# Rework of a GLU kernel's SBUF plan: three input-sized slots, groups of four rows per partition, and products packed into the group's own input slot

A Trainium2 kernel in Tile, reviewed for correctness before it was run.

## The reference

~~~python
import numpy as np
def setup_inputs():
    return {
        "x": np.random.randn(8192, 8192).astype(np.float32),
    }
def reference(x: np.ndarray) -> np.ndarray:
    a, b = np.split(x, 2, axis=-1)
    return a * (1 / (1 + np.exp(-b)))
import numpy as _np_drawn
_drawn = setup_inputs
def setup_inputs():
    _np_drawn.random.seed(32211537)
    return _drawn()
~~~

## The kernel before

This version passed the check below.

~~~python
from contextlib import ExitStack
import concourse.bass as bass
import concourse.tile as tile
from concourse import mybir
from concourse._compat import with_exitstack
P = 128
R = 2
SLOTS = 2
class _Count:
    def __init__(self, ctx, nc, name):
        self.sem = ctx.enter_context(nc.semaphore(name))
        self.value = 0
    def raised_by(self, ins, by):
        ins.then_inc(self.sem, by)
        self.value += by
        return self.value
def _plan(n_tiles):
    whole = [(0, 8)]
    fourths = [(0, 2), (2, 4), (4, 6), (6, 8)]
    loads = [whole] * n_tiles
    works = [whole] * n_tiles
    stores = [whole] * n_tiles
    works[0] = fourths
    works[n_tiles - 1] = fourths
    stores[n_tiles - 1] = fourths
    return loads, works, stores
def _glu(ctx, nc, x, out):
    fp32 = mybir.dt.float32
    SIG = mybir.ActivationFunctionType.Sigmoid
    n_rows, n_cols = x.shape
    half = n_cols // 2
    n_tiles = n_rows // (P * R)
    x_t = x.rearrange("(n p r) m -> n p (r m)", p=P, r=R)
    out_t = out.rearrange("(n p r) m -> n p (r m)", p=P, r=R)
    loads, works, stores = _plan(n_tiles)
    def sbuf(name, cols):
        return ctx.enter_context(nc.sbuf_tensor(name, [P, cols], fp32)).ap()
    xs = [sbuf(f"x_sb{k}", R * n_cols) for k in range(SLOTS)]
    os = [sbuf(f"o_sb{k}", R * half) for k in range(SLOTS)]
    count = lambda name: _Count(ctx, nc, name)
    sig_done, mul_done, left = count("sig"), count("mul"), count("left")
    loaded = [[count(f"loaded{k}_{j}") for j in range(1)] for k in range(SLOTS)]
    stored = [[count(f"stored{k}_{j}") for j in range(4)] for k in range(SLOTS)]
    def meet(a, b):
        return a[0] < b[1] and b[0] < a[1]
    load_at, mul_at, store_at = {}, {}, {}
    def wait(engine, ins, needs):
        for c, v in needs[:-1]:
            engine.wait_ge(c.sem, v)
        i = ins()
        if needs:
            c, v = needs[-1]
            i._wait_ge(c.sem, v)
        return i
    def load(i):
        for j, (lo, hi) in enumerate(loads[i]):
            free = [mul_at[i - SLOTS, k] for k, w in enumerate(works[i - SLOTS]) if meet(w, (lo, hi))] if i >= SLOTS else []
            c = slice(lo * n_cols // 4, hi * n_cols // 4)
            ins = wait(
                nc.sync,
                lambda: nc.sync.dma_start(out=xs[i % SLOTS][:, c], in_=x_t[i][:, c]),
                [(mul_done, max(free))] if free else [],
            )
            count = loaded[i % SLOTS][j]
            load_at[i, j] = (count, count.raised_by(ins, 16))
    def store(i, j):
        lo, hi = stores[i][j]
        done = max(mul_at[i, k] for k, w in enumerate(works[i]) if meet(w, (lo, hi)))
        c = slice(lo * half // 4, hi * half // 4)
        ins = wait(
            nc.scalar,
            lambda: nc.scalar.dma_start(out=out_t[i][:, c], in_=os[i % SLOTS][:, c]),
            [(mul_done, done)],
        )
        count = stored[i % SLOTS][j]
        store_at[i, j] = (count, count.raised_by(ins, 16))
    def work(i, k):
        lo, hi = works[i][k]
        rows = xs[i % SLOTS].rearrange("p (r h m) -> p r h m", r=R, h=2)
        packed = os[i % SLOTS].rearrange("p (r m) -> p r m", r=R)
        if hi - lo == 8:
            r, c = slice(0, R), slice(0, half)
        else:
            r = slice(lo // 4, lo // 4 + 1)
            c = slice(lo % 4 * half // 4, (lo % 4 + hi - lo) * half // 4)
        b = rows[:, r, 1, c]
        landed = [load_at[i, j] for j, s in enumerate(loads[i]) if meet(s, (lo, hi))]
        sig = wait(nc.scalar, lambda: nc.scalar.activation(out=b, in_=b, func=SIG), landed)
        at = sig_done.raised_by(sig, 1)
        gone = [store_at[i - SLOTS, j] for j, s in enumerate(stores[i - SLOTS]) if meet(s, (lo, hi))] if i >= SLOTS else []
        mul = wait(
            nc.vector,
            lambda: nc.vector.tensor_mul(out=packed[:, r, c], in0=rows[:, r, 0, c], in1=b),
            gone + [(sig_done, at)],
        )
        mul_at[i, k] = mul_done.raised_by(mul, 1)
    load(0)
    load(1)
    for i in range(n_tiles):
        due = 0
        behind = 1 if i == n_tiles - 1 else 0
        for k in range(len(works[i])):
            work(i, k)
            ready = works[i][k - behind][1] if k >= behind else 0
            if k < len(works[i]) - 1:
                while due < len(stores[i]) and stores[i][due][1] <= ready:
                    store(i, due)
                    due += 1
        if i + SLOTS < n_tiles:
            load(i + SLOTS)
        while due < len(stores[i]):
            store(i, due)
            due += 1
    for engine in (nc.sync, nc.scalar):
        left.raised_by(engine.drain(), 1)
    last = store_at[n_tiles - 1, len(stores[n_tiles - 1]) - 1][0]
    used = [c for slot in loaded + stored for c in slot] + [sig_done, mul_done, left]
    for c in used:
        if c is not last and c.value:
            nc.gpsimd.wait_ge(c.sem, c.value)
    nums = sorted(c.sem.num for c in used)
    lo = nums[0]
    for n in sorted([last.sem.num, nums[-1] + 1]):
        if n > lo:
            nc.gpsimd.sem_clear(range(lo, n))
        lo = n + 1
    final = nc.sync.wait_ge(last.sem, last.value).ins
    back = mybir.SyncUpdate(
        sync_type="semaphore",
        id=last.sem.num,
        ant_name=final.sync_info.on_wait[0].ant_name,
        update_mode="sem-sub-imm",
        update_value=last.value,
        update_reg=None,
    )
    block = nc.main_func.blocks[-1].instructions
    block[len(block) - 1] = mybir.InstEventSemaphore(
        name=nc.get_next_instruction_name(),
        engine=mybir.EngineType.SP,
        debug=final.debug,
        sync_info=mybir.SyncInfo(on_wait=list(final.sync_info.on_wait), on_update=[back]),
    )
def _arrange(nc, made):
    SP = mybir.EngineType.SP
    entry, block = nc.main_func.blocks[0].instructions, nc.main_func.blocks[-1].instructions
    mine = list(block)[made:]
    load = next(i for i in mine if i.engine == SP and i.opcode == "DMACopy")
    mine.remove(load)
    block[:] = mine
    where = next(k for k, i in enumerate(entry) if i.engine == SP and i.opcode == "Drain")
    entry.insert(where, load)
@with_exitstack
def kernel_body(
    ctx: ExitStack,
    tc: tile.TileContext,
    x: bass.AP,
    out: bass.AP,
):
    nc = tc.nc
    tc.close()
    tc.compile()
    made = len(nc.main_func.blocks[-1].instructions)
    _glu(ctx, nc, x, out)
    _arrange(nc, made)
_INS = ['x']
_OUTS = [((8192, 4096), 'float32')]
def kernel(**inputs):
    import numpy as _np
    import concourse.bacc as _bacc
    import concourse.tile as _tile
    from concourse import mybir as _mybir
    from concourse.bass_utils import run_bass_kernel_spmd as _run
    nc = _bacc.Bacc("TRN2", target_bir_lowering=False, num_devices=1)
    arrays, args = {}, []
    for name in _INS:
        a = _np.ascontiguousarray(inputs[name])
        if a.dtype.kind in "iu":
            a = a.astype(_np.int64)
        arrays[f"in_{name}_dram"] = a
        args.append(nc.dram_tensor(f"in_{name}_dram", a.shape, _mybir.dt.from_np(a.dtype), kind="ExternalInput").ap())
    for i, (shape, dtype) in enumerate(_OUTS):
        dt = _mybir.dt.from_np(_np.dtype(dtype))
        args.append(nc.dram_tensor(f"out_{i}_dram", shape, dt, kind="ExternalOutput").ap())
    with _tile.TileContext(nc) as tc:
        kernel_body(tc, *args)
    r = _run(nc, [arrays], core_ids=[0])
    got = tuple(r.results[0][f"out_{i}_dram"] for i in range(len(_OUTS)))
    return got[0]
~~~

## The change

The kernel computes `a * sigmoid(b)` over an 8192 by 8192 input with hand-placed semaphores. It drops the separate output buffers and keeps three 64 KiB slots per partition. Each group of 512 rows is loaded as two halves, and all its products are packed into the slot of the first half, over inputs already consumed. One 64 KiB-per-partition store then replaces two smaller ones for most groups, while the first and last groups are split finer to shorten the ramp and the tail.

~~~diff
--- before.py
+++ after.py
@@ -4,117 +4,105 @@
 from concourse import mybir
 from concourse._compat import with_exitstack
 P = 128
 R = 2
-SLOTS = 2
+H = 2
 class _Count:
     def __init__(self, ctx, nc, name):
         self.sem = ctx.enter_context(nc.semaphore(name))
         self.value = 0
     def raised_by(self, ins, by):
         ins.then_inc(self.sem, by)
         self.value += by
         return self.value
-def _plan(n_tiles):
-    whole = [(0, 8)]
-    fourths = [(0, 2), (2, 4), (4, 6), (6, 8)]
-    loads = [whole] * n_tiles
-    works = [whole] * n_tiles
-    stores = [whole] * n_tiles
-    works[0] = fourths
-    works[n_tiles - 1] = fourths
-    stores[n_tiles - 1] = fourths
-    return loads, works, stores
 def _glu(ctx, nc, x, out):
     fp32 = mybir.dt.float32
     SIG = mybir.ActivationFunctionType.Sigmoid
     n_rows, n_cols = x.shape
     half = n_cols // 2
-    n_tiles = n_rows // (P * R)
-    x_t = x.rearrange("(n p r) m -> n p (r m)", p=P, r=R)
-    out_t = out.rearrange("(n p r) m -> n p (r m)", p=P, r=R)
-    loads, works, stores = _plan(n_tiles)
-    def sbuf(name, cols):
-        return ctx.enter_context(nc.sbuf_tensor(name, [P, cols], fp32)).ap()
-    xs = [sbuf(f"x_sb{k}", R * n_cols) for k in range(SLOTS)]
-    os = [sbuf(f"o_sb{k}", R * half) for k in range(SLOTS)]
+    quarter = half // 2
+    n_groups = n_rows // (P * R * H)
+    x_t = x.rearrange("(g p h r) m -> g h p (r m)", p=P, h=H, r=R)
+    out_t = out.rearrange("(g p q) m -> g p (q m)", p=P, q=H * R)
+    slots = [ctx.enter_context(nc.sbuf_tensor(f"x_sb{k}", [P, R * n_cols], fp32)).ap() for k in range(3)]
     count = lambda name: _Count(ctx, nc, name)
     sig_done, mul_done, left = count("sig"), count("mul"), count("left")
-    loaded = [[count(f"loaded{k}_{j}") for j in range(1)] for k in range(SLOTS)]
-    stored = [[count(f"stored{k}_{j}") for j in range(4)] for k in range(SLOTS)]
-    def meet(a, b):
-        return a[0] < b[1] and b[0] < a[1]
-    load_at, mul_at, store_at = {}, {}, {}
+    loaded = [[count(f"loaded{k}_{j}") for j in range(2)] for k in range(3)]
+    stored = [[count(f"stored{k}_{j}") for j in range(6)] for k in range(2)]
+    def slot(g, h):
+        return 1 if h else 2 * (g % 2)
     def wait(engine, ins, needs):
         for c, v in needs[:-1]:
             engine.wait_ge(c.sem, v)
         i = ins()
         if needs:
             c, v = needs[-1]
             i._wait_ge(c.sem, v)
         return i
-    def load(i):
-        for j, (lo, hi) in enumerate(loads[i]):
-            free = [mul_at[i - SLOTS, k] for k, w in enumerate(works[i - SLOTS]) if meet(w, (lo, hi))] if i >= SLOTS else []
-            c = slice(lo * n_cols // 4, hi * n_cols // 4)
+    load_at, mul_at, store_at = {}, {}, {}
+    def load(g, h, needs=(), parts=1):
+        width = R * n_cols // parts
+        for j in range(parts):
+            c = slice(j * width, (j + 1) * width)
             ins = wait(
                 nc.sync,
-                lambda: nc.sync.dma_start(out=xs[i % SLOTS][:, c], in_=x_t[i][:, c]),
-                [(mul_done, max(free))] if free else [],
+                lambda: nc.sync.dma_start(out=slots[slot(g, h)][:, c], in_=x_t[g, h][:, c]),
+                list(needs),
             )
-            count = loaded[i % SLOTS][j]
-            load_at[i, j] = (count, count.raised_by(ins, 16))
-    def store(i, j):
-        lo, hi = stores[i][j]
-        done = max(mul_at[i, k] for k, w in enumerate(works[i]) if meet(w, (lo, hi)))
-        c = slice(lo * half // 4, hi * half // 4)
+            by = loaded[slot(g, h)][j]
+            at = (by, by.raised_by(ins, 16))
+            for r in range(R) if parts == 1 else [j]:
+                load_at[g, h, r] = at
+    def work(g, h, k):
+        r, c = k // 2, k % 2 * quarter
+        rows = slots[slot(g, h)]
+        a = rows[:, r * n_cols + c : r * n_cols + c + quarter]
+        b = rows[:, r * n_cols + half + c : r * n_cols + half + c + quarter]
+        to = (h * R + r) * half + c
+        sig = wait(nc.scalar, lambda: nc.scalar.activation(out=b, in_=b, func=SIG), [load_at[g, h, r]])
+        at = sig_done.raised_by(sig, 1)
+        mul = wait(
+            nc.vector,
+            lambda: nc.vector.tensor_mul(out=slots[slot(g, 0)][:, to : to + quarter], in0=a, in1=b),
+            [(sig_done, at)],
+        )
+        mul_at[g, h, k] = mul_done.raised_by(mul, 1)
+    def store(g, lo, hi, done):
+        c = slice(lo * quarter, hi * quarter)
         ins = wait(
             nc.scalar,
-            lambda: nc.scalar.dma_start(out=out_t[i][:, c], in_=os[i % SLOTS][:, c]),
+            lambda: nc.scalar.dma_start(out=out_t[g][:, c], in_=slots[slot(g, 0)][:, c]),
             [(mul_done, done)],
         )
-        count = stored[i % SLOTS][j]
-        store_at[i, j] = (count, count.raised_by(ins, 16))
-    def work(i, k):
-        lo, hi = works[i][k]
-        rows = xs[i % SLOTS].rearrange("p (r h m) -> p r h m", r=R, h=2)
-        packed = os[i % SLOTS].rearrange("p (r m) -> p r m", r=R)
-        if hi - lo == 8:
-            r, c = slice(0, R), slice(0, half)
-        else:
-            r = slice(lo // 4, lo // 4 + 1)
-            c = slice(lo % 4 * half // 4, (lo % 4 + hi - lo) * half // 4)
-        b = rows[:, r, 1, c]
-        landed = [load_at[i, j] for j, s in enumerate(loads[i]) if meet(s, (lo, hi))]
-        sig = wait(nc.scalar, lambda: nc.scalar.activation(out=b, in_=b, func=SIG), landed)
-        at = sig_done.raised_by(sig, 1)
-        gone = [store_at[i - SLOTS, j] for j, s in enumerate(stores[i - SLOTS]) if meet(s, (lo, hi))] if i >= SLOTS else []
-        mul = wait(
-            nc.vector,
-            lambda: nc.vector.tensor_mul(out=packed[:, r, c], in0=rows[:, r, 0, c], in1=b),
-            gone + [(sig_done, at)],
-        )
-        mul_at[i, k] = mul_done.raised_by(mul, 1)
-    load(0)
-    load(1)
-    for i in range(n_tiles):
-        due = 0
-        behind = 1 if i == n_tiles - 1 else 0
-        for k in range(len(works[i])):
-            work(i, k)
-            ready = works[i][k - behind][1] if k >= behind else 0
-            if k < len(works[i]) - 1:
-                while due < len(stores[i]) and stores[i][due][1] <= ready:
-                    store(i, due)
-                    due += 1
-        if i + SLOTS < n_tiles:
-            load(i + SLOTS)
-        while due < len(stores[i]):
-            store(i, due)
-            due += 1
+        of = store_at.setdefault(g, [])
+        by = stored[g % 2][len(of)]
+        of.append((by, by.raised_by(ins, 16)))
+    load(0, 0, parts=2)
+    load(0, 1)
+    load(1, 0)
+    for g in range(n_groups):
+        first, final = g == 0, g == n_groups - 1
+        for k in range(4):
+            work(g, 0, k)
+            if first and k == 1:
+                store(g, 0, 2, mul_at[g, 0, 1])
+        if final:
+            store(g, 0, 2, mul_at[g, 0, 1])
+            store(g, 2, 4, mul_at[g, 0, 3])
+        for k in range(4):
+            work(g, 1, k)
+            if final and k > 0:
+                store(g, 3 + k, 4 + k, mul_at[g, 1, k - 1])
+        if final:
+            store(g, 7, 8, mul_at[g, 1, 3])
+            break
+        load(g + 1, 1, [(mul_done, mul_at[g, 1, 3])])
+        store(g, 2 if first else 0, 8, mul_at[g, 1, 3])
+        if g + 2 < n_groups:
+            load(g + 2, 0, store_at[g])
     for engine in (nc.sync, nc.scalar):
         left.raised_by(engine.drain(), 1)
-    last = store_at[n_tiles - 1, len(stores[n_tiles - 1]) - 1][0]
+    last = store_at[n_groups - 1][-1][0]
     used = [c for slot in loaded + stored for c in slot] + [sig_done, mul_done, left]
     for c in used:
         if c is not last and c.value:
             nc.gpsimd.wait_ge(c.sem, c.value)
~~~

## The check

The check is the build for the chip, then a run in the instruction-level simulator with its race detector on. The run must end, and the outputs must be finite and agree with the reference within bounds. The ways it can end:

A. it passes
B. a data race: two accesses to the same memory (SBUF, PSUM or DRAM) that nothing orders, a PSUM bank conflict among them
C. a semaphore race: a wait that different increments can meet, or an increment or clear that is not ordered with a wait and can change what the wait sees
D. deadlock or hang: instructions wait on each other for ever, whether the build finds the cycle, the simulator stops, or the run times out
E. NaN or inf turns up in an output or on the way
F. wrong values: finite, but they differ from the reference by more than the check allows
G. a read of memory that was never written or still holds another tile's data, or an access out of bounds
H. the build refuses the kernel: no space, an operand or instruction that the hardware rules do not allow, or a check of the builder such as low-precision accumulation
I. the chip stops the program with an error

## The review, before the run

**Sizes and layout.** `n_groups` is 16 and `quarter` is 2048. Three slots of 16384 fp32 take 192 KiB per partition, the same total as before. In `x_t`, partition p of a group holds four consecutive rows, with h choosing rows 0–1 or 2–3. `out_t` packs the same four rows, and `to = (h * R + r) * half + c` matches that order. The largest DMA row is 64 KiB, as the old loads were.

**In-place packing, the riskiest part.** For h=0:
- k=0 reads [0,2048) and [4096,6144) and writes [0,2048).
- k=1 reads [2048,4096) and [6144,8192) and writes [2048,4096).
- k=2 reads [8192,10240) and [12288,14336) and writes [4096,6144).
- k=3 reads [10240,12288) and [14336,16384) and writes [6144,8192).

For h=1 the inputs are in slot 1 and the writes cover [8192,16384) in order. Every overwritten range was consumed by an earlier multiply, or is exactly the current `in0`. No multiply reads another's output, and no output range is written twice within a group.

**Sigmoid against later overwrite.** The range [4096,6144) is written by sigmoid k=0 and overwritten by multiply k=2. That multiply waits on `[(sig_done, at)]` at a later count, and only ScalarE raises `sig_done`, in order. Load to multiply is ordered through the sigmoid's wait on `load_at[g, h, r]`, the same transitive path as before.

**Place of least trust.** Multiply (g,0,0) reads [4096,6144) and multiply (g,0,2) writes it. In middle groups only VectorE program order separates them. The same holds for (g,0,2) against (g,1,0), and for the other reused ranges. This is write-after-read on one engine, at least two multiplies apart. The Trainium skill's VectorE page measures stale data for same-engine read-after-write without a semaphore, and there is none of that here. The same page says the next operation does not normally start until the pipe empties, so a later write should not overtake earlier reads. The remaining risk is a detector that demands a semaphore even here.

**Slot reuse.** Slot 1 is reloaded by `load(g + 1, 1, [(mul_done, mul_at[g, 1, 3])])`, after every sigmoid and multiply on it. Slots 0 and 2 are reloaded by `load(g + 2, 0, store_at[g])`. This waits for every store of group g: two for g=0, one otherwise. Each store set follows the group's last `mul_done` count, so multiplies reading that slot are covered too.

**Stores beside writes.**
- The early store of group 0 reads [0,4096), while later multiplies write from 4096 up.
- In group 15, stores (0,2) and (2,4) read below 8192, while the second half writes above it.
- Stores (4,5), (5,6), (6,7) and (7,8) each wait for the multiply that produced their range.
- DRAM ranges are disjoint and cover all 8 quarters.

**Semaphores.**
- `load(0, 0, parts=2)` uses `loaded[0][0]` and `loaded[0][1]`. Row r waits on its own part.
- Later loads raise only index 0, and only after the previous value was waited on.
- Group 15 makes six stores, so `stored[1]` is filled exactly. `stored[1][0]` ends at 128 and the others at 16.
- Store 13 is waited on by `load(15, 0)` before store 15 raises the same semaphore. Store 12 is covered by `load(14, 0)`.
- `sig_done` and `mul_done` end at 128.
- `last` is `stored[1][5]`, raised once. GpSimd waits on every other nonzero count before clearing.

**Deadlock.** Sync issues load(g+1,1), then load(g+2,0). The first needs multiplies of group g, whose loads were already issued. The second needs the store of group g, which ScalarE issues after that group's sigmoids. No cycle exists.

**Entry-block move.** `_arrange` moves the first SP load, which is part 0 of `load(0, 0)` and carries no wait. This is safe.

**Numerics and uninitialised reads.** The operations are the same as before. Every byte that is read has been loaded or multiplied first.

Chances: A 82%, B 10%, C 2%, D 1%, E 0.5%, F 1.5%, G 1%, H 1.5%, I 0.5%.
Forecast: A

## The result

The version failed with a data race.

~~~text
RaceCondition: Single-core race (core 0)
WRITE(x_sb0) without proper synchronization with prior op READ(x_sb0) which is DVE instruction #3, but this WRITE is only synchronized with DVE instructions through #2.
Prior Instruction I-93 : DVE TensorTensor wait:S[sig]>=3 out=[dt.float32@x_sb0_set+4096:[[16384, 128], [1, 2048]]] in=[dt.float32@x_sb0_set+8192:[[16384, 128], [1, 2048]], dt.float32@x_sb0_set+12288:[[16384, 128], [1, 2048]]] op=AluOpType.mult  update:S[mul]++1
Current Instruction I-97 : DVE TensorTensor wait:S[sig]>=5 out=[dt.float32@x_sb0_set+8192:[[16384, 128], [1, 2048]]] in=[dt.float32@x_sb1_set:[[16384, 128], [1, 2048]], dt.float32@x_sb1_set+4096:[[16384, 128], [1, 2048]]] op=AluOpType.mult  update:S[mul]++1
~~~

## The repair

A later version passed the same check. Against the failing version:

~~~diff
--- before.py
+++ after.py
@@ -58,12 +58,15 @@
         a = rows[:, r * n_cols + c : r * n_cols + c + quarter]
         b = rows[:, r * n_cols + half + c : r * n_cols + half + c + quarter]
         to = (h * R + r) * half + c
+        over = []
+        if (h, k) in ((0, 2), (1, 0)):
+            over = [(mul_done, mul_at[g, 0, 1 if h == 0 else 3])]
         sig = wait(nc.scalar, lambda: nc.scalar.activation(out=b, in_=b, func=SIG), [load_at[g, h, r]])
         at = sig_done.raised_by(sig, 1)
         mul = wait(
             nc.vector,
             lambda: nc.vector.tensor_mul(out=slots[slot(g, 0)][:, to : to + quarter], in0=a, in1=b),
-            [(sig_done, at)],
+            over + [(sig_done, at)],
         )
         mul_at[g, h, k] = mul_done.raised_by(mul, 1)
     def store(g, lo, hi, done):
~~~

## Which parts matter

Each of these was run through the same check:

- only the part of the repair at lines 61 to 61 (from `sig = wait(nc.scalar, lambda: nc.scalar.activation(out=b, in_=b, func=`) of the failing version: failed with a data race, as before

## Why

**The fault.** The change drops the separate output buffers and writes each product into the group's first input slot. The multiply now waits only on its sigmoid: `[(sig_done, at)],`. From k=2 on, its output range holds inputs that an earlier VectorE multiply reads. Nothing in that wait says the earlier multiply has finished.

**The pair in the message.** In group 0 the multiplies are numbered in code order.
- #3 is (0,0,2). It waits for sig>=3, reads `x_sb0` at 8192 and 12288, and writes at 4096.
- #5 is (0,1,0). It waits for sig>=5, reads `x_sb1`, and writes `x_sb0` at 8192. There `to = (h * R + r) * half + c` is 2 × 4096 = 8192.

#5 therefore overwrites the `in0` of #3. Both run on VectorE, and the message shows that the checker does not accept queue order as proof that #3 has completed.

**Why "through #2".** For group 0, `store(g, 0, 2, mul_at[g, 0, 1])` is issued on ScalarE after the second sigmoid and waits for mul>=2. Sigmoids 3, 4 and 5 follow it in ScalarE's queue. A multiply of group 0 that waits for sig>=3 or more is thus ordered behind multiplies #1 and #2, and no further.

That early store covers #3 and #4, which overwrite what #1 and #2 read. The first unprotected write is #5 against #3.

**Other groups, counted from the code.** In groups 1 to 14 no store stands between the sigmoids. The previous group's last store waits for multiplies no later than that group's own. So (g,0,2) over the bytes read by (g,0,0) is open as well, and so are (g,0,3) over (g,0,1) and all four h=1 multiplies over (g,0,2) and (g,0,3).

In group 15 the second of the two stores before the second half waits for `mul_at[g, 0, 3]`, which covers h=1. The h=0 pairs stay open. The run stopped at its first report, so none of these later pairs was shown failing.

**The repair.** `over` adds a wait on `mul_done` in two places.
- (h,k) = (0,2) waits for `mul_at[g, 0, 1]`, so the first two multiplies have completed before their b ranges are overwritten. k=3 follows the same wait on VectorE.
- (1,0) waits for `mul_at[g, 0, 3]`, so all h=0 reads are done before the upper half of the slot is written. The other three h=1 multiplies follow that wait. In group 0 the value is 4, which includes #3.

Each value is reached by multiplies issued earlier on the same engine, so the waits cannot close a cycle. They are real semaphore waits that establish completion, so they order the accesses and do not merely hide the report.

By the code, the (0,2) wait is redundant in group 0 and the (1,0) wait is redundant in group 15, where stores already supply the order.

**What decides.** The part at line 61 only computes `over`. Run alone it failed as before, because nothing used the list. The effective line is `over + [(sig_done, at)],`, which needs that definition. Each of the two waits alone was not run.

## On a chip

Harm on a chip is not shown. The Trainium skill's VectorE page measures staleness for a same-engine read after a write, and reports that one intervening DVE op removes it. This fault is a write after a read, and in the reported pair multiply #4 stands between, so the hazard looks remote, but neither a skill page nor a chip run settles it.

## The review in hindsight

The review found the place. Under least trust it wrote "In middle groups only VectorE program order separates them" and "The same holds for (g,0,2) against (g,1,0)", and it named a detector that demands a semaphore as the remaining risk. It then chose A and gave B 10%.

The step that went wrong is "so a later write should not overtake earlier reads." That answers what the engine probably does. The check asks whether something orders the two accesses. The page it cited also says the drain is a start-to-start gap and not a data-visibility fence, and that an operation which is not held starts earlier.

It also did not ask whether the passing version had ever relied on this. There the multiplies read `xs` and wrote `os`, and reuse of `os` went through `gone`. So that pass gave no evidence that the detector accepts VectorE queue order.

Restricting the gap to middle groups was right in group 0 for (g,0,0) against (g,0,2), but it left out the pair that failed first. In group 0 the early store orders only the first two multiplies, so (0,0,2) against (0,1,0) is open in the very first trip.

## What to carry to other kernels

When a change packs results over inputs in place, list for each write the earlier instruction that reads those bytes, even on the same engine, and find the semaphore wait or explicit drain that proves it has completed. In hand-synchronised code this race detector does not take VectorE queue order as that proof. Work out how far indirect waits reach, as with a store queued ahead of a later sigmoid, because they can cover the first pairs and leave the next open. In the repair, a wait on VectorE's own completion count at the first overwriting multiply of each half also serves the multiplies queued after it, for the reads that its count includes.
